# Start-up loads and gain transposes, HGRN level products, head order of the score and value products, and idle-time transposes around the router

A Trainium2 kernel in raw Bass, reviewed for correctness before it was run.

## The reference

~~~python
import jax, jax.numpy as jnp
from jax import lax
import numpy as np
D_MODEL = 1024
BATCH = 1
SEQ = 256
DEPTH = 2
CHUNK = 64
QBLOCK = 128
HG_HEADS = 4
HG_DK = 128
HG_DV = 128
HG_WIDTH = HG_HEADS * HG_DK
SA_HEADS = 8
SA_DH = 64
SA_WIDTH = SA_HEADS * SA_DH
SA_LATENT = 128
IDX_HEADS = 4
IDX_DIM = 64
TOPK_MAX = 256
SB_HEADS = 8
SB_DH = 64
SB_WIDTH = SB_HEADS * SB_DH
N_BRANCH = 3
BRANCH_WIDTH = 512
D_FF = 2816
N_EXPERTS = 8
TOP_K_EXPERTS = 2
D_FF_EXPERT = 2816
N_DENSE = (DEPTH + 1) // 2
N_MOE = DEPTH // 2
PLE_DIM = 256
EPS = 1e-6
IN_SPLITS = (HG_WIDTH, HG_WIDTH, HG_HEADS * HG_DV, HG_HEADS * HG_DV,
             SA_WIDTH, SA_LATENT, IDX_HEADS * IDX_DIM, IDX_DIM, IDX_HEADS,
             SB_WIDTH, SB_WIDTH, SB_WIDTH, N_BRANCH * D_MODEL)
IN_WIDTH = sum(IN_SPLITS)
kernel_name = "hybrid_hgrn2_dsa_stickbreak_moe_block"
F32 = jnp.float32
def rmsnorm(x, g):
    xf = x.astype(F32)
    y = xf * lax.rsqrt(jnp.mean(xf * xf, axis=-1, keepdims=True) + EPS)
    return (y * g.astype(F32)).astype(x.dtype)
def hgrn2_mixer(q_in, f_in, i_in, g_in, lb, onorm):
    B, S, _ = q_in.shape
    nC = S // CHUNK
    lbf = lb.astype(F32)
    fpre = f_in.astype(F32)
    q = jax.nn.silu(q_in.astype(F32))
    log_f = jnp.log(lbf + (1.0 - lbf) * jax.nn.sigmoid(fpre))
    k = (1.0 - lbf) * jax.nn.sigmoid(-fpre)
    v = i_in.astype(F32)
    def to_chunks(t, d):
        return t.reshape(B, nC, CHUNK, HG_HEADS, d).transpose(1, 0, 3, 2, 4)
    causal = jnp.tril(jnp.ones((CHUNK, CHUNK), dtype=bool))[None, None, :, :, None]
    def step(state, inp):
        qc, kc, vc, lfc = inp
        b = jnp.cumsum(lfc, axis=2)
        diff = b[:, :, :, None, :] - b[:, :, None, :, :]
        decay = jnp.exp(jnp.where(causal, diff, -jnp.inf))
        scores = jnp.einsum('bhtd,bhsd,bhtsd->bhts', qc, kc, decay)
        o = jnp.einsum('bhts,bhsv->bhtv', scores, vc) + \
            jnp.einsum('bhtd,bhdv->bhtv', qc * jnp.exp(b), state)
        b_last = b[:, :, -1:, :]
        state = jnp.exp(b_last[:, :, 0, :])[..., None] * state + \
            jnp.einsum('bhsd,bhsv->bhdv', kc * jnp.exp(b_last - b), vc)
        return state, o
    state0 = jnp.zeros((B, HG_HEADS, HG_DK, HG_DV), F32)
    _, o = lax.scan(step, state0, (to_chunks(q, HG_DK), to_chunks(k, HG_DK),
                                   to_chunks(v, HG_DV), to_chunks(log_f, HG_DK)))
    o = o.transpose(1, 0, 3, 2, 4).reshape(B, S, HG_HEADS, HG_DV)
    o = rmsnorm(o, onorm).reshape(B, S, HG_HEADS * HG_DV)
    o = o * jax.nn.silu(g_in.astype(F32))
    return o.astype(q_in.dtype)
def dsa_mixer(q_in, c_in, iq_in, ik_in, iw_in, cnorm, wk, wv):
    B, S, _ = q_in.shape
    nb = S // QBLOCK
    topk = min(TOPK_MAX, S // 4)
    c = rmsnorm(c_in, cnorm)
    k = c @ wk
    v = c @ wv
    q = q_in.reshape(B, S, SA_HEADS, SA_DH)
    iq = iq_in.reshape(B, S, IDX_HEADS, IDX_DIM)
    ik = ik_in.astype(F32)
    iw = iw_in * (IDX_HEADS ** -0.5)
    kchunk = jnp.arange(S) // CHUNK
    gather = jax.vmap(lambda t, idx: t[idx])
    def blocks(t):
        return t.reshape((B, nb, QBLOCK) + t.shape[2:]).swapaxes(0, 1)
    def attend(blk):
        qb, iqb, iwb, qchunk = blk
        isc = jnp.einsum('bthd,bsd->bths', iqb.astype(F32), ik)
        isc = jnp.einsum('bths,bth->bts', jax.nn.relu(isc), iwb.astype(F32))
        adm = kchunk[None, :] <= qchunk[:, None]
        isc = jnp.where(adm[None], isc, -jnp.inf)
        _, sel = lax.top_k(isc, topk)
        valid = kchunk[sel] <= qchunk[None, :, None]
        k_sel = gather(k, sel).astype(F32)
        v_sel = gather(v, sel).astype(F32)
        logits = jnp.einsum('bthd,btkd->bthk', qb.astype(F32), k_sel) * (SA_DH ** -0.5)
        logits = jnp.where(valid[:, :, None, :], logits, -jnp.inf)
        w = jax.nn.softmax(logits, axis=-1)
        return jnp.einsum('bthk,btkd->bthd', w, v_sel)
    qchunks = (jnp.arange(S) // CHUNK).reshape(nb, QBLOCK)
    o = lax.map(attend, (blocks(q), blocks(iq), blocks(iw), qchunks))
    o = o.swapaxes(0, 1).reshape(B, S, SA_WIDTH)
    return o.astype(q_in.dtype)
def stick_breaking_mixer(q_in, k_in, v_in):
    B, S, _ = q_in.shape
    q = q_in.reshape(B, S, SB_HEADS, SB_DH).astype(F32)
    k = k_in.reshape(B, S, SB_HEADS, SB_DH).astype(F32)
    v = v_in.reshape(B, S, SB_HEADS, SB_DH).astype(F32)
    scale = SB_DH ** -0.5
    outs = []
    for j in range(S // QBLOCK):
        start = j * QBLOCK
        end = start + QBLOCK
        z = jnp.einsum('bthd,bshd->bhts', q[:, start:end], k[:, :end]) * scale
        t_pos = start + jnp.arange(QBLOCK)
        s_pos = jnp.arange(end)
        strict = s_pos[None, :] < t_pos[:, None]
        log_keep = jnp.where(strict, jax.nn.log_sigmoid(-z), 0.0)
        after = lax.cumsum(log_keep, axis=3, reverse=True) - log_keep
        A = jnp.where(strict, jnp.exp(jax.nn.log_sigmoid(z) + after), 0.0)
        outs.append(jnp.einsum('bhts,bshd->bthd', A, v[:, :end]))
    o = jnp.concatenate(outs, axis=1).reshape(B, S, SB_WIDTH)
    return o.astype(q_in.dtype)
def swiglu(v, wg, wu, wd):
    return (jax.nn.silu(v @ wg) * (v @ wu)) @ wd
def moe_swiglu(v, router, wg, wu, wd):
    logits = (v @ router).astype(F32)
    top_val, top_idx = lax.top_k(logits, TOP_K_EXPERTS)
    top_w = jax.nn.softmax(top_val, axis=-1)
    combine = jnp.sum(jax.nn.one_hot(top_idx, N_EXPERTS, dtype=F32) * top_w[..., None], axis=-2)
    combine = combine.astype(v.dtype)
    y = jnp.zeros_like(v)
    for e in range(N_EXPERTS):
        y = y + combine[..., e:e + 1] * swiglu(v, wg[e], wu[e], wd[e])
    return y
def setup_inputs(seed: int = 0) -> dict:
    key = jax.random.key(seed)
    ks = jax.random.split(key, 24)
    D = D_MODEL
    def nrm(k, shape, fan_in):
        return jax.random.normal(k, shape, F32) * (fan_in ** -0.5)
    def gain(k, shape):
        return 1.0 + 0.02 * jax.random.normal(k, shape, F32)
    return {
        "x": jax.random.normal(ks[0], (BATCH, SEQ, D), F32),
        "p": jax.random.normal(ks[1], (DEPTH, BATCH, SEQ, PLE_DIM), F32),
        "lb_param": 0.1 * jax.random.normal(ks[2], (DEPTH, HG_WIDTH), F32),
        "norm_mix": gain(ks[3], (DEPTH, D)),
        "w_in": nrm(ks[4], (DEPTH, D, IN_WIDTH), D),
        "hg_onorm": gain(ks[5], (DEPTH, HG_DV)),
        "sa_cnorm": gain(ks[6], (DEPTH, SA_LATENT)),
        "sa_wk": nrm(ks[7], (DEPTH, SA_LATENT, SA_DH), SA_LATENT),
        "sa_wv": nrm(ks[8], (DEPTH, SA_LATENT, SA_DH), SA_LATENT),
        "w_branch": nrm(ks[9], (DEPTH, N_BRANCH, BRANCH_WIDTH, D), BRANCH_WIDTH),
        "w_out": nrm(ks[10], (DEPTH, D, D), D),
        "norm_ffn": gain(ks[11], (DEPTH, D)),
        "dense_wg": nrm(ks[12], (N_DENSE, D, D_FF), D),
        "dense_wu": nrm(ks[13], (N_DENSE, D, D_FF), D),
        "dense_wd": nrm(ks[14], (N_DENSE, D_FF, D), D_FF),
        "moe_router": nrm(ks[15], (N_MOE, D, N_EXPERTS), D),
        "moe_wg": nrm(ks[16], (N_MOE, N_EXPERTS, D, D_FF_EXPERT), D),
        "moe_wu": nrm(ks[17], (N_MOE, N_EXPERTS, D, D_FF_EXPERT), D),
        "moe_wd": nrm(ks[18], (N_MOE, N_EXPERTS, D_FF_EXPERT, D), D_FF_EXPERT),
        "norm_ple": gain(ks[19], (DEPTH, D)),
        "ple_gate": nrm(ks[20], (DEPTH, D, D), D),
        "ple_proj": nrm(ks[21], (DEPTH, PLE_DIM, D), PLE_DIM),
        "norm_final": gain(ks[22], (D,)),
    }
def reference(x, p, lb_param, norm_mix, w_in, hg_onorm, sa_cnorm, sa_wk, sa_wv, w_branch,
              w_out, norm_ffn, dense_wg, dense_wu, dense_wd, moe_router, moe_wg, moe_wu,
              moe_wd, norm_ple, ple_gate, ple_proj, norm_final):
    B, S, D = x.shape
    lb_sm = jax.nn.softmax(lb_param.astype(F32), axis=0)
    lb_all = jnp.cumsum(lb_sm, axis=0) - lb_sm[0:1]
    split_points = np.cumsum(np.array(IN_SPLITS))[:-1]
    h = x
    for i in range(DEPTH):
        u = rmsnorm(h, norm_mix[i])
        z = u @ w_in[i]
        (hq, hf, hi, hg, sq, sc, iq, ik, iw, bq, bk, bv, gz) = jnp.split(z, split_points, axis=-1)
        a = hgrn2_mixer(hq, hf, hi, hg, lb_all[i], hg_onorm[i])
        b = dsa_mixer(sq, sc, iq, ik, iw, sa_cnorm[i], sa_wk[i], sa_wv[i])
        c = stick_breaking_mixer(bq, bk, bv)
        branches = jnp.stack([a, b, c], axis=2)
        proj = jnp.einsum('bsnw,nwd->bsnd', branches, w_branch[i])
        gates = jax.nn.sigmoid(gz.astype(F32)).reshape(B, S, N_BRANCH, D).astype(proj.dtype)
        merged = jnp.sum(gates * proj, axis=2)
        h = h + merged @ w_out[i]
        v = rmsnorm(h, norm_ffn[i])
        if i % 2 == 0:
            j = i // 2
            h = h + swiglu(v, dense_wg[j], dense_wu[j], dense_wd[j])
        else:
            j = i // 2
            h = h + moe_swiglu(v, moe_router[j], moe_wg[j], moe_wu[j], moe_wd[j])
        ple_g = jax.nn.sigmoid((rmsnorm(h, norm_ple[i]) @ ple_gate[i]).astype(F32)).astype(h.dtype)
        h = h + ple_g * (p[i] @ ple_proj[i])
    return rmsnorm(h, norm_final)
_drawn_inputs = setup_inputs
def setup_inputs(seed=0):
    import zlib
    import numpy as np
    out = dict(_drawn_inputs(seed))
    spreads = {}
    factors = {'lb_param': 5.36,
     'hg_onorm': 3.237,
     'sa_cnorm': 3.633,
     'norm_ple': 6.096,
     'norm_final': 2.832}
    for name, (base, spread) in spreads.items():
        noise = np.random.default_rng([zlib.crc32(name.encode()), seed]).standard_normal(out[name].shape)
        drawn = base * np.exp(spread * noise) if base else spread * noise
        out[name] = __import__('jax').numpy.asarray(drawn.astype(out[name].dtype))
    for name, factor in factors.items():
        out[name] = (out[name] * factor).astype(out[name].dtype)
    return out
~~~

## The kernel before

This version passed the check below.

Parts that the change does not touch are left out, as marked.

~~~python
import concourse.bass as bass
from concourse import mybir
from contextlib import ExitStack
P = 128
SEQ, D = 256, 1024
DEPTH = 2
NT = SEQ // P
KC = D // P
WIDTH = 512
HG_H, SA_H, SB_H, DH, IDX_H = 4, 8, 8, 64, 4
TOPK = 64
FF = 2816
FS = 256
NS = FF // FS
NE = 8
PLE = 256
EPS = 1e-6
SCALE = DH ** -0.5
GRAN = 4 * 512
RAW = 4
RAW_MOE = 6
WR = 3
REPLACED = -3.0e38
MASKED = -1.0e30
COLS = dict(bq=3012, bk=3524, bv=4036, sq=2048, sx=2560, hq=0, hf=512, hi=1024, hg=1536, gz=4548)
SLICES = [(COLS[n], 452 if n == "sx" else 512) for n in ("bq", "bk", "sx", "bv", "sq", "hq", "hf", "hi", "hg")]
BRANCHES = (2, 1, 0)
SLICES += [(COLS["gz"] + n * D + half * 512, 512) for n in BRANCHES for half in range(2)]
NZ = len(SLICES)
IN_ORDER = [(0, 0), (1, 0), (0, 1), (1, 1)] + [(s, q) for s in range(2, NZ) for q in range(2)]
SLICE_DONE = {g: s for g, (s, q) in enumerate(IN_ORDER) if q == 1}
PLE_ORDER = ["proj"] + [(half, q) for half in range(2) for q in range(2)]
T_BANKS = dict(mix=(2, 6), merged=(4, 6), ffn=(4, 6), moe=(4, 6), ple=(0, 4))
DOWN = (0, 4)
PROJ, GATE = (2, 6), (0, 4)
G_BR = 2 * NZ
G_OUT = G_BR + 6
G_FF = G_OUT + 4
# ... lines 39 to 41 left out
PER_E = 3 * NS
N_MOE = NE * PER_E
def build(nc, x, p, lb_param, norm_mix, w_in, hg_onorm, sa_cnorm, sa_wk, sa_wv, w_branch, w_out,
# ... lines 45 to 48 left out
    ALU, ACT, AX = mybir.AluOpType, mybir.ActivationFunctionType, mybir.AxisListType
    ctx = ExitStack()
    with ctx:
        def sb(name, cols, dt=f32):
            return ctx.enter_context(nc.sbuf_tensor(name, [P, cols], dt))
        def sem(name):
            return ctx.enter_context(nc.semaphore(name))
# ... lines 56 to 58 left out
        ARENA = RAW * GRAN + 18688
# ... lines 60 to 75 left out
        v_dram = nc.dram_tensor("v_rows", (SEQ, D), f32).ap()
        ps = ctx.enter_context(nc.psum_tensor("ps", [P, 8 * 512], f32))
# ... lines 78 to 81 left out
        WORK = RAW * GRAN
        ZHG = WORK + 6144
        T = ZHG + 4096
        def wk(off, n):
            return arena[:, off:off + n]
        def zs(i, t, n=512):
            base = WORK + (2 * i + t) * 512 if i < 5 else ZHG + (2 * (i - 5) + t) * 512
            if i >= 9:
# ... lines 90 to 104 left out
        def rstd(r, t=None):
            o = (2, 105)[r % 2]
            return small[:, o:o + 2] if t is None else small[:, o + t:o + t + 1]
        last_ss = small[:, 107:111]
        css, crstd = small[:, 4:6], small[:, 6:8]
        hss, hrstd = small[:, 8:16], small[:, 16:24]
        mx, nmx = small[:, 24:40], small[:, 40:56]
        sums, rsums = small[:, 56:72], small[:, 72:88]
        top8, iwh, zero = small[:, 88:96], small[:, 96:104], small[:, 104:105]
        consts, x_landed, p_landed, layer_consts = sem("consts"), sem("x_landed"), sem("p_landed"), sem("layer_consts")
        gains_landed, gains_turned, gains_ready, gain_row_landed = (sem("gains_landed"), sem("gains_turned"),
                                                                    sem("gains_ready"), sem("gain_row_landed"))
        landed = [sem(f"raw_landed{i}") for i in range(RAW)]
        moe_landed = [sem(f"moe_raw_landed{i}") for i in range(RAW_MOE)]
        pool_consts, pool_chain, dve_chain = sem("pool_consts"), sem("pool_chain"), sem("dve_chain")
        lb_shifted, lb_exp, lb_done = sem("lb_shifted"), sem("lb_exp"), sem("lb_done")
        hi_ready, lo_ready, gemm_done = sem("hi_ready"), sem("lo_ready"), sem("gemm_done")
        acc_out_act, acc_out_dve = sem("acc_out_act"), sem("acc_out_dve")
        squares, rstd_ready, u_ready = sem("squares"), sem("rstd_ready"), sem("u_ready")
# ... lines 124 to 183 left out
        ORDER = [("up", 0, 0), ("up", 0, 1)]
# ... lines 185 to 203 left out
        AT = {4: [0], 5: [1, 2], 6: [3], 7: [4, 5], 8: [6, 7], 9: [8, 9], 10: [10], 11: [11], 12: [12], 13: [13], 14: [14],
              15: [15], 17: [16], 18: [17], 19: [18], 20: [19, 20]}
        AT.update({g: [g] for g in range(21, 33)})
        N_STEPS = 33
        LEVEL0 = 22
        AT_DVE = dict(AT)
        AT_DVE.update({16: [16], 17: [], 18: [17], 19: []})
        ACT_STEPS = [0, 4, 5, 6, 7, 8, 9, 10, 11, 12, 16, 17, 18, 19, 20, 21, 31, 32]
        DVE_STEPS = [0, 2, 3, 4, 7, 9, 10, 11, 14, 15, 16, 17, 19, 20, 21] + list(range(22, 33))
        def upto(steps, layer, i):
            return layer * len(steps) + sum(s <= i for s in steps)
        A_BR, A_OUT = NZ, NZ + 6
        ACT_OUT = list(range(NZ))
        DVE_OUT = [0, 1, 2, 3, 4, 6, 7, 8] + list(range(A_BR, A_OUT))
        def h_ready(layer, stage, half):
            return 6 * layer + 2 * ("out", "ffn", "ple").index(stage) + half + 1
        QT, KT, K0, K1, BETA, SCAN = T, T + 1024, T + 2048, T + 3072, T + 4096, T + 7168
        SQT, IQT, IKT, CT, KT2, VD = T, WORK, WORK + 512, T + 1792, T + 2048, T + 2304
        PB, PT0, PT1 = T + 4096, T + 7168, (T, T + 2944)
        ISC, RELU = (WORK + 5120, WORK + 5248), (WORK + 5504, WORK + 1024)
        HQ, HK, HF, HS, HACC, HCROSS, HSG, HGS = (T, T + 1024, T + 2048, T + 3072, T + 4096, T + 5120, T + 5632,
                                                  T + 6656)
        HX = (ZHG, ZHG + 1024)
        PNAT = T + 7936
        SA_PARTS = [(8, 128, 0, 0), (4, 256, 1024, 8), (4, 256, 2048, 12)]
        DSIL, DFF = T, T + 512
# ... lines 230 to 237 left out
        LOGITS, COMB, SEL, POS = T, T + 32, T + 64, T + 96
        TOP, GAP = T + 128, T + 160
        VO, FFTO = T + 3072, T + 4096
        SIL, FFN_, CPN, CSB, Y = T + 256, T + 512, T + 768, T + 1024, T + 1536
        y_hi, y_lo_, place_t = ahi[:, 0:D], alo[:, 0:D], ahi[:, D:D + 512]
        VT = T + 3072
        XN = T + 4096
        XG, FFT = 2048, 4096
        PT = (4096, XG)
        def blocks(ap, m):
            return ap.rearrange("p (b two m) -> p b two m", two=2, m=m)
        def width_of(n):
# ... lines 250 to 260 left out
        def halves(a, ring, w):
            return [a[:, ring * GRAN + 1024 * i:ring * GRAN + 1024 * (i + 1)]
                    .rearrange("p (c f) -> p c f", c=2)[:, :, 0:w] for i in range(2)]
        def head_place(i, heads):
            return (i % 2) * (heads // 2) + (i // 2) % (heads // 2)
        def sa_out(dst, tile, par, first):
# ... lines 267 to 270 left out
        N_ALL = M0 + N_MOE + 5
        def constants_of(layer):
            return [(cnorm[:, :], sa_cnorm[layer].partition_broadcast(P))] + \
                [(dst[:, i * DH:(i + 1) * DH], src) for dst, src in ((wk2, sa_wk[layer]), (wv2, sa_wv[layer]))
                 for i in range(2)]
        def overflow(eng):
            eng.wait_ge(pos_ready, 1)
            return eng.If(eng.value_load(biggest[0:1, 0:1]) > P)
        @block.sync
        def _(sp):
            def split(n):
                sp.wait_ge(lo_ready, 2 * (n + 1))
            for t in range(NT):
                sp.dma_start(h[:, t * D:(t + 1) * D], x[0, t * P:(t + 1) * P, :]).then_inc(x_landed, 16)
            for n in range(M0):
                if RAW <= n < RAW + DEPTH:
                    i = n - RAW
                    sp.dma_start(lbp[:, i * HG_H:(i + 1) * HG_H], lb_param[i].rearrange("(h d) -> d h", d=P),
                                 allow_slow_non_contiguous=True).then_inc(consts, 16)
                if RAW + DEPTH <= n < RAW + DEPTH + 3:
                    i = 2 * (n - RAW - DEPTH)
                    for dst, src in constants_of(0)[i:i + 2]:
                        sp.dma_start(dst, src).then_inc(layer_consts, 16)
                if n == L1:
                    sp.dma_start(router[:, :].rearrange("p (c e) -> p c e", e=NE),
# ... lines 296 to 298 left out
                for src, how, w in granule(n // L1, n % L1):
                    sp.dma_start(place(n % RAW, how, w), src).then_inc(landed[n % RAW], 16)
            split(M0 - 1)
            sp.wait_ge(at_ready, 4 * 6)
            for m in range(N_MOE):
                split(M0 + m - RAW_MOE)
# ... lines 305 to 309 left out
                for src, how, w in ff_granule(m % PER_E, up, moe_wg, moe_wu, down):
                    sp.dma_start(place(m % RAW_MOE, how, w), src).then_inc(moe_landed[m % RAW_MOE], 16)
            for q in range(5):
                m = N_MOE + q
                split(M0 + m - RAW_MOE)
                for src, how, w in granule(1, G_PLE0 + q):
                    sp.dma_start(place(m % RAW_MOE, how, w), src).then_inc(moe_landed[m % RAW_MOE], 16)
            split(M0 + N_MOE - 1)
            with overflow(sp):
                with sp.Fori(0, NE) as e:
                    with sp.Fori(0, NS) as j:
# ... lines 321 to 325 left out
                        for q in range(3):
                            sp.wait_ge(o_used, e * (3 * NS + 1) + j * 3 + q + 1)
                            for src, how, w in ff_granule((0, 1, PER_E - 1)[q], over_up, moe_wg, moe_wu, over_down):
                                sp.dma_start(place(RAW_MOE - 1, how, w), src).then_inc(o_landed, 16)
            for t in range(NT):
                sp.wait_ge(out_scaled[t], 1)
                sp.dma_start(out[0, t * P:(t + 1) * P, :], u_nat(t)).then_inc(stored, 16)
            sp.wait_ge(stored, 16 * NT)
        @block.gpsimd
        def _(pool):
# ... lines 336 to 415 left out
        def _(act):
# ... lines 417 to 458 left out
            def sb_sigmoids(part, first):
                keep, beta = wk(K0 if part != 1 else K1, 1024), wk(BETA + 1024 * part, 1024)
                nc.scalar.activation(keep, bank(first, 1024), ACT.Sigmoid, scale=-SCALE).then_inc(sb_sig, 1)
                nc.scalar.activation(beta, bank(first, 1024), ACT.Sigmoid, scale=SCALE).then_inc(sb_sig, 1)
            def exps(layer, part):
# ... lines 464 to 470 left out
            def mixer(layer, i):
                if i <= 21 and i != 13 or i >= 31:
                    act.wait_ge(pe_step, layer * N_STEPS + i + 1)
                if i == 0:
                    act.wait_ge(pool_consts, 5)
                    copy(wk(QT, 1024), bank(4, 1024)).then_inc(act_step, 1)
                elif i in (1, 2, 3):
                    if i == 3:
                        act.wait_ge(dve_step, upto(DVE_STEPS, layer, 2))
                    sb_sigmoids(i - 1, 6 if i == 2 else 4)
                elif i in (4, 6, 8):
                    if i == 4:
                        act.wait_ge(dve_step, upto(DVE_STEPS, layer, 3))
                    dst, first = {4: (K1, 6), 6: (QT, 4), 8: (KT, 6)}[i]
                    copy(wk(dst, 1024), bank(first, 1024)).then_inc(act_step, 1)
# ... lines 486 to 520 left out
                elif i == 31:
                    nc.scalar.activation(wk(HSG, 1024), bank(6, 1024), ACT.Square).then_inc(act_step, 1)
                elif i == 32:
                    nc.scalar.activation(ahi[:, 4096:5120], bank(4, 1024), ACT.Copy, scale=onorm(layer)).then_inc(act_step, 1)
            def ffT_hi(s):
                o = FFT + 256 * (s % 2)
                nc.scalar.activation(ahi[:, o:o + 256], bank(4, 256), ACT.Copy).then_inc(m_thi, 1)
            for i, src in enumerate((norm_mix, norm_ffn, norm_ple)):
                act.dma_start(gain_rows[2 * KC * i:2 * KC * (i + 1), :], src.rearrange("i (c k) -> (i c) k", k=P))\
                    .then_inc(gains_landed, 16)
            act.dma_start(gain_rows[6 * KC:6 * KC + DEPTH, :], hg_onorm).then_inc(gains_landed, 16)
            for layer in range(DEPTH):
                base = layer * L1
                if layer == 0:
                    act.wait_ge(pool_consts, 2)
                    copy(lbt[:, 12:13], ident[:, 0:1])
                    act.wait_ge(gains_ready, 1)
                    hi_of_transposes("mix", 0, 0)
                    convert(0)
                    convert(1)
                    hi_of_transposes("mix", 1, 0)
                    convert(2)
                    norm_squares(x_landed, 32)
                for g in range(G_OUT):
                    if g in SLICE_DONE:
                        s = SLICE_DONE[g]
                        act.wait_ge(gemm_done, base + g + 1)
                        if s == 0:
                            act.wait_ge(rstd_ready, 3 * layer + 1)
                        b = 2 * (s % 2)
                        if s == 5:
                            for t in range(NT):
# ... lines 553 to 557 left out
                        else:
                            if s == 9:
                                act.wait_ge(pe_step, layer * N_STEPS + 12)
                                act.wait_ge(dve_step, upto(DVE_STEPS, layer, 11))
                            if s == 14:
                                act.wait_ge(dve_step, upto(DVE_STEPS, layer, 16))
                            for t in range(NT):
                                last = nc.scalar.activation(zs(s, 0, 1024)[:, t * 512:(t + 1) * 512], bank(b + t), ACT.Sigmoid,
# ... lines 566 to 579 left out
                    if layer == 1 and g == 0:
                        norm_squares(h_half, h_ready(0, "ple", 1))
                act.wait_ge(dve_step, upto(DVE_STEPS, layer, 32))
                act.dma_start(wk(PNAT, NT * PLE).rearrange("p (t f) -> p t f", t=NT),
                              p[layer, 0].rearrange("(t q) f -> q t f", q=P)).then_inc(p_landed, 16)
                if layer == 1:
                    load_gain_row(norm_ffn[1])
# ... lines 587 to 606 left out
                else:
                    act.wait_ge(h_half, h_ready(1, "out", 1))
                    square_of(0)
                    for c in range(4, 6):
# ... lines 611 to 719 left out
        def _(dve):
            V = nc.vector
# ... lines 722 to 813 left out
            def mixer(layer, i):
# ... lines 815 to 821 left out
                if i == 0:
                    V.tensor_copy(wk(KT, 1024), bank(6, 1024)).then_inc(dve_step, 1)
                elif i in (2, 3, 4):
                    sb_scan(layer, i - 2)
                elif i == 7:
# ... lines 827 to 829 left out
                    dve.wait_ge(act_step, upto(ACT_STEPS, layer, 7))
                    index_scores(layer, 0).then_inc(dve_step, 1)
                elif i == 9:
                    dve.wait_ge(act_step, upto(ACT_STEPS, layer, 9))
                    index_scores(layer, 1).then_inc(dve_step, 1)
                    dve.wait_ge(dve_step, upto(DVE_STEPS, layer, 9))
                    select_top(0, 2)
                elif i == 10:
                    dve.wait_ge(act_step, upto(ACT_STEPS, layer, 10))
                    lo_of(alo[:, 2048:3072], bank(4, 1024), ahi[:, 2048:3072]).then_inc(dve_step, 1)
                    dve.wait_ge(c_rstd, layer + 1)
                    dve.wait_ge(layer_consts, 80 * (layer + 1))
                    for t in range(NT):
                        c = zs(2, t)[:, 0:P]
# ... lines 844 to 847 left out
                elif i == 11:
                    V.tensor_copy(wk(CT, 256), bank(4, 256)).then_inc(dve_step, 1)
                    select_top(0, 3)
                    link(select_done(0))
# ... lines 852 to 854 left out
                elif i == 14:
                    select_top(1, 3)
                    select_done(1).then_inc(dve_step, 1)
                elif i == 15:
                    dve.wait_ge(dve_step, upto(DVE_STEPS, layer, 14))
                    sa_logits(layer, 1, 4)
                    sa_normalise(layer, 0).then_inc(dve_step, 1)
                elif i == 16:
                    sa_logits(layer, 2, 6)
                    sa_normalise(layer, 1).then_inc(dve_step, 1)
                elif i == 17:
                    sa_normalise(layer, 2).then_inc(dve_step, 1)
                elif i in (19, 20):
                    dve.wait_ge(act_step, upto(ACT_STEPS, layer, i))
                    for par in range(2):
                        o, s = sa_out(alo, i - 19, par, 6 if i == 19 else 4)
                        last = lo_of(o, s, sa_out(ahi, i - 19, par, 6)[0])
                    last.then_inc(dve_step, 1)
                    V.memset(wk(HACC if i == 19 else HS, 1024), 0.0 if i == 19 else 1.0)
                elif i == 21:
                    dve.wait_ge(lb_done, 1)
                    dve.wait_ge(pool_consts, 5)
                    for k in range(2):
                        dve.wait_ge(hg_sig, 2 * layer + k + 1)
                        for hh in range(HG_H):
# ... lines 880 to 883 left out
                            else:
                                a = wk(HK + hh * SEQ, SEQ)
                                last = V.tensor_scalar(a, a, oml[:, j:j + 1], None, ALU.mult)
                    last.then_inc(dve_step, 1)
                    dve.wait_ge(dve_step, upto(DVE_STEPS, layer, 21))
                    dve.wait_ge(act_step, upto(ACT_STEPS, layer, 21))
                elif i < 30:
                    level = i - LEVEL0
                    if level > 0:
                        hg_grow(1 << (level - 1))
                    hg_build(level)
                    acc = wk(HACC, 1024).rearrange("p (a t) -> p a t", t=P)
                    V.copy_predicated(acc, masks[:, level * P:(level + 1) * P].unsqueeze(1).broadcast_to([P, 8, P]),
                                      bank(4 if level % 2 == 0 else 6, 1024).rearrange("p (a t) -> p a t", t=P))\
                        .then_inc(dve_step, 1)
                    if level == 0:
                        dve.wait_ge(hg_gsig, layer + 1)
                        V.tensor_tensor(wk(ZHG + 3072, 1024), wk(ZHG + 3072, 1024), wk(HGS, 1024), ALU.mult).then_inc(hg_gs, 1)
                    dve.wait_ge(dve_step, upto(DVE_STEPS, layer, i))
                elif i == 30:
                    V.tensor_copy(wk(HCROSS, 512), bank(4)).then_inc(dve_step, 1)
                elif i == 31:
                    dve.wait_ge(act_step, upto(ACT_STEPS, layer, 31))
                    V.reduce_sum(hss, wk(HSG, 1024).rearrange("p (a v) -> p a v", v=P), AX.X).then_inc(hg_ss, 1)
# ... lines 908 to 910 left out
                    dve.wait_ge(hg_rstd, layer + 1)
                    V.tensor_tensor(o, o, hrstd.unsqueeze(2).broadcast_to([P, 8, P]), ALU.mult).then_inc(dve_step, 1)
                elif i == 32:
                    dve.wait_ge(act_step, upto(ACT_STEPS, layer, 32))
                    V.scalar_tensor_tensor(out=alo[:, 4096:5120], in0=bank(4, 1024), scalar=onorm(layer),
                                           in1=ahi[:, 4096:5120].bitcast(f32), op0=ALU.mult, op1=ALU.subtract).then_inc(dve_step, 1)
            def add_to_h(out_view, psum_view):
                return V.tensor_tensor(out_view, out_view, psum_view, ALU.add)
# ... lines 919 to 921 left out
            def lower_bounds():
                dve.wait_ge(consts, 32)
                l0, l1 = lbp[:, 0:HG_H], lbp[:, HG_H:2 * HG_H]
                link(V.tensor_tensor(lbt[:, 8:12], l0, l1, ALU.max))
# ... lines 926 to 931 left out
                link(V.tensor_tensor(lbt[:, 4:8], lbt[:, 4:8], lbt[:, 12:16], ALU.mult))
                V.tensor_tensor(lb[:, 0:4], lbt[:, 0:4], lbt[:, 0:4], ALU.subtract)
                link(V.tensor_tensor(lb[:, 4:8], lbt[:, 0:4], lbt[:, 4:8], ALU.add))
                link(V.tensor_tensor(lb[:, 4:8], lb[:, 4:8], lbt[:, 0:4], ALU.subtract))
                V.tensor_scalar(oml[:, :], lb[:, :], -1.0, 1.0, ALU.mult, ALU.add).then_inc(lb_done, 1)
            for layer in range(DEPTH):
                base = layer * L1
                if layer == 0:
                    dve.wait_ge(gains_turned, 1)
                    V.tensor_copy(gains[:, :], bank(4, 6 * KC + DEPTH)).then_inc(gains_ready, 1)
                    dve.wait_ge(gains_ready, 1)
                    lo_of_transposes("mix", 0, 0)
                    convert(0)
                    convert(1)
                    lo_of_transposes("mix", 1, 0)
                    convert(2)
                for g in range(G_OUT):
                    if g in SLICE_DONE and SLICE_DONE[g] < 9 and SLICE_DONE[g] != 5:
                        s = SLICE_DONE[g]
                        dve.wait_ge(gemm_done, base + g + 1)
                        if s == 0:
                            dve.wait_ge(rstd_ready, 3 * layer + 1)
                        V.tensor_scalar(zs(s, 1, SLICES[s][1]), bank(2 * (s % 2) + 1, SLICES[s][1]), rstd(3 * layer, 1), None,
                                        ALU.mult).then_inc(acc_out_dve, 1)
                    if g >= G_BR:
                        bi, half = (g - G_BR) // 2, (g - G_BR) % 2
# ... lines 958 to 982 left out
                def add_out(half):
                    dve.wait_ge(gemm_done, base + G_OUT + 2 * half + 2)
                    a = A_OUT + half
                    add_to_h(h_half_of(half), bank(2 * (a % 2), 1024).rearrange("p (t f) -> p t f", t=NT)).then_inc(h_half, 1)
                add_out(0)
                convert(base + G_OUT + 1 + WR)
# ... lines 989 to 992 left out
                def times_gain(half):
                    dve.wait_ge(gain_row_landed, 16)
                    dve.wait_ge(h_half, h_ready(1, "out", half))
                    V.tensor_tensor(wk(ZHG + 1024, 2 * D).rearrange("p (t f) -> p t f", t=NT)[:, :, half * 512:half * 512 + 512],
                                    h_half_of(half), gain_row[:, half * 512:half * 512 + 512].unsqueeze(1)
                                    .broadcast_to([P, NT, 512]), ALU.mult).then_inc(hg_natural, 1)
                if layer == 0:
                    lo_of_p()
# ... lines 1001 to 1198 left out
            dve.wait_ge(rstd_ready, 3 * DEPTH + 1)
            V.tensor_scalar(u_nat(0), u_nat(0), rstd(3 * DEPTH, 0), None, ALU.mult).then_inc(out_scaled[0], 1)
        @block.tensor
        def _(pe):
            TE = nc.tensor
# ... lines 1204 to 1208 left out
            def split_ready(n, half):
                pe.wait_ge(lo_ready, 2 * n + half + 1)
            def narrow(n, ring, a_base, chunk, outs, w, a_pitch=SEQ, first=False, last=False, operand=None, between=None):
                for half in range(2):
                    if half == 1 and between is not None:
# ... lines 1214 to 1262 left out
            evens = [0]
            def head_rows(i):
                return slice(DH * (i % 2), DH * (i % 2) + DH)
            def after_act(layer, i):
                pe.wait_ge(act_step, upto(ACT_STEPS, layer, i))
            def after_dve(layer, i):
                pe.wait_ge(dve_step, upto(DVE_STEPS, layer, i))
            def rows_products(q_off, k_off, heads, tile, first, one_bank=False):
                n = P * (tile + 1)
                for k, i in sorted((head_place(i, len(heads)), i) for i in heads):
                    r = head_rows(i)
                    q = q_off + (i // 2) * SEQ + tile * P
                    ko = k_off(i)
                    last = TE.matmul(bank(first, n, k * n), arena[r, q:q + P], arena[r, ko:ko + n],
                                     start=True, stop=True)
                    if one_bank and k == len(heads) // 2 - 1:
                        evens[0] += 1
                        last.then_inc(even_heads, 1)
                        pe.wait_ge(even_heads, evens[0])
# ... lines 1282 to 1286 left out
            def mixer(layer, i):
# ... lines 1288 to 1321 left out
                    after_act(layer, 5)
                    last = rows_products(IQT, lambda n: IKT, range(4), 0, 7, one_bank=True)
                elif i == 9:
                    after_act(layer, 6)
                    last = rows_products(IQT, lambda n: IKT, range(4), 1, 4)
                elif i == 10:
                    after_act(layer, 9)
                    pe.wait_ge(acc_out_act, upto(ACT_OUT, layer, 3))
                    pe.wait_ge(acc_out_dve, upto(DVE_OUT, layer, 3))
                    for n in range(SB_H):
                        o = bank(4, SEQ, (n // 2) * SEQ)[head_rows(n)]
                        v = [zs(3, t)[:, n * DH:(n + 1) * DH] for t in range(NT)]
                        TE.matmul(o[:, 0:P], v[0], wk(K1 + head_place(n, 8) * P, P), start=True, stop=True)
                        at1 = (QT if n < 4 else KT) + head_place(n, 4) * SEQ
                        TE.matmul(o[:, P:SEQ], v[0], wk(at1, P), start=True, stop=False)
                        last = TE.matmul(o[:, P:SEQ], v[1], wk(at1 + P, P), start=False, stop=True)
                elif i == 11:
                    after_act(layer, 10)
                    after_dve(layer, 10)
                    pe.wait_ge(c_ready, layer + 1)
                    pe.wait_ge(acc_out_act, upto(ACT_OUT, layer, 4))
                    pe.wait_ge(acc_out_dve, upto(DVE_OUT, layer, 4))
                    for t in range(NT):
                        for c in range(4):
                            TE.transpose(bank(6, P, c * SEQ + t * P), zs(4, t)[:, c * P:(c + 1) * P], ident[:, :])
                        last = TE.transpose(bank(4, P, t * P), zs(2, t)[:, 0:P], ident[:, :])
                elif i == 12:
                    after_act(layer, 11)
                    after_dve(layer, 11)
                    pe.wait_ge(layer_consts, 80 * (layer + 1))
                    TE.matmul(bank(6, SEQ), wk2[:, :], wk(CT, SEQ), start=True, stop=True)
                    for t in range(NT):
# ... lines 1354 to 1387 left out
                elif i == 22:
                    after_dve(layer, 21)
                    after_act(layer, 21)
                    for k in range(8):
                        last = TE.matmul(bank(4, P, k * P), wk(HK + k * P, P), wk(HQ + k * P, P), start=True, stop=True)
                elif i < 30:
                    level = i - 23
                    pe.wait_ge(hg_x, 8 * layer + level + 1)
                    after_dve(layer, i - 2)
                    for k in range(8):
                        xs = wk(HX[level % 2] + k * P, P)
                        last = TE.matmul(bank(6 if level % 2 == 0 else 4, P, k * P), xs, xs, start=True, stop=True)
                elif i == 30:
                    pe.wait_ge(hg_x, 8 * layer + 8)
                    after_dve(layer, 28)
                    for k in range(HG_H):
                        xs = HX[1] + k * SEQ
                        last = TE.matmul(bank(4, P, k * P), wk(xs, P), wk(xs + P, P), start=True, stop=True)
                elif i == 31:
                    after_dve(layer, 30)
                    for k in range(HG_H):
                        v = [zs(7, t)[:, k * P:(k + 1) * P] for t in range(NT)]
                        TE.matmul(bank(6, P, k * P), wk(HACC + 2 * k * P, P), v[0], start=True, stop=True)
                        TE.matmul(bank(7, P, k * P), wk(HCROSS + k * P, P), v[0], start=True, stop=False)
                        last = TE.matmul(bank(7, P, k * P), wk(HACC + (2 * k + 1) * P, P), v[1], start=False, stop=True)
                elif i == 32:
                    after_dve(layer, 31)
                    for k in range(HG_H):
                        for t in range(NT):
                            last = TE.transpose(bank(4, P, k * SEQ + t * P), wk(HGS + t * 512 + k * P, P), ident[:, :])
                last.then_inc(pe_step, 1)
            def keep_busy(n):
                for _ in range(n):
                    last = TE.transpose(bank(5, P), ident[:, :], ident[:, :])
                return last
            pe.wait_ge(pool_consts, 2)
            keep_busy(16)
            pe.wait_ge(gains_landed, 64)
            rows = 6 * KC + DEPTH
            TE.transpose(bank(4, rows), gain_rows[0:rows, :], ident[0:rows, 0:rows]).then_inc(gains_turned, 1)
            pe.wait_ge(x_landed, 32)
            for half in range(2):
                transpose_h("mix", half)
            keep_busy(24)
            for layer in range(DEPTH):
                base = layer * L1
                for g in range(G_OUT):
                    n = base + g
                    if g < G_BR:
                        s, q = IN_ORDER[g]
                        if q == 0:
                            acc_free(layer, s)
                        narrow(n, n % WR, 0, 4 * q, accs(layer, s, SLICES[s][1]), SLICES[s][1],
                               first=q == 0, last=q == 1,
                               operand=at_split(layer, "mix", q) if s == 0 else None)
                        if layer == 1 and g == 0:
                            pe.wait_ge(h_half, h_ready(0, "ple", 1))
                            transpose_h("mix", 1)
                    else:
                        k = g - G_BR
                        if k % 2 == 0:
                            after_act(layer, (10, 20, 32)[k // 2])
                            after_dve(layer, (10, 20, 32)[k // 2])
                        acc_free(layer, A_BR + k)
                        def merged(half):
                            pe.wait_ge(merged_ready, 2 * layer + half + 1)
                            transpose_half("merged", half, lambda c, t: zs(9 + c // 4, t)[:, (c % 4) * P:(c % 4 + 1) * P])
                        narrow(n, n % WR, 2048 + 1024 * (k // 2), 0, accs(layer, A_BR + k, 512), 512,
# ... lines 1456 to 1458 left out
                def turn_p():
                    pe.wait_ge(p_landed, 16 * (layer + 1))
                    for c in range(2):
                        for t in range(NT):
# ... lines 1463 to 1465 left out
                for g in range(G_OUT, G_FF):
# ... lines 1467 to 1474 left out
                    if g == G_OUT + 2:
                        pe.wait_ge(h_half, h_ready(layer, "out", 0))
                        transpose_h("ffn" if layer == 0 else "moe", 0)
                if layer == 0:
                    def rest_of_h():
                        pe.wait_ge(pt_lo, 1)
                        pe.wait_ge(h_half, h_ready(0, "out", 1))
                        transpose_h("ffn", 1)
                    def turn_ff(i):
# ... lines 1484 to 1491 left out
                    for k, (kind, j, q) in enumerate(ORDER):
# ... lines 1493 to 1500 left out
                        else:
# ... lines 1502 to 1507 left out
                            else:
                                for half, done in ((0, down_half), (1, gemm_done)):
                                    by_half(n, n % WR, 2048 + 512 * (j % 2), half, [bank(DOWN[half] + t) for t in range(NT)],
                                            False, True).then_inc(done, 1)
                        if i is not None and i < NS - 1:
                            turn_ff(i)
                else:
# ... lines 1515 to 1520 left out
                        return last
                    pe.wait_ge(vt_act, 4)
                    router_products(range(4))
                    pe.wait_ge(h_half, h_ready(1, "out", 1))
                    transpose_h("moe", 1)
                    pe.wait_ge(vt_act, 6)
                    router_products(range(4, 6))
                    pe.wait_ge(vt_dve, 2)
                    router_products(range(6, 8)).then_inc(router_done, 1)
                    pe.wait_ge(sel_ready, 1)
                    s0, s1 = wk(SEL, NE), wk(SEL + 16, NE)
                    TE.matmul(bank(1, NE, 0), later[:, :], s0, start=True, stop=True)
                    TE.matmul(bank(1, NE, 8), ones[:, :], s0, start=True, stop=False)
                    TE.matmul(bank(1, NE, 8), later[:, :], s1, start=False, stop=True).then_inc(pos_done, 1)
                    TE.matmul(bank(4, NE), ones[:, :], s0, start=True, stop=False)
                    TE.matmul(bank(4, NE), ones[:, :], s1, start=False, stop=True).then_inc(total_done, 1)
                    def gather(half, ready, onehot_value, done):
                        pe.wait_ge(ready, onehot_value)
                        for c in range(4):
                            for t in range(NT):
                                o = bank(6 + half, P, c * P)
                                vc = t * D + (4 * half + c) * P
                                TE.matmul(o, ahi[:, vc:vc + P], psel[:, t * P:(t + 1) * P], start=t == 0, stop=False)
                                last = TE.matmul(o, alo[:, vc:vc + P], psel[:, t * P:(t + 1) * P], start=False, stop=t == 1)
                        last.then_inc(done, 1)
                    def tokens_of_slots():
# ... lines 1547 to 1701 left out
_INS = ["x", "p", "lb_param", "norm_mix", "w_in", "hg_onorm", "sa_cnorm", "sa_wk", "sa_wv", "w_branch", "w_out",
        "norm_ffn", "dense_wg", "dense_wu", "dense_wd", "moe_router", "moe_wg", "moe_wu", "moe_wd", "norm_ple",
        "ple_gate", "ple_proj", "norm_final"]
def kernel(**inputs):
# ... lines 1706 to 1711 left out
    for name in _INS:
        a = _np.ascontiguousarray(inputs[name])
        arrays[f"in_{name}"] = a
        args.append(nc.dram_tensor(f"in_{name}", a.shape, _mybir.dt.from_np(a.dtype), kind="ExternalInput").ap())
    args.append(nc.dram_tensor("out_h", (1, SEQ, D), _mybir.dt.float32, kind="ExternalOutput").ap())
# ... lines 1717 to 1720 left out
~~~

## The change

The change shortens the tensor engine's waits. The input is loaded by column halves and the norm gains are turned in two steps, so the first projection starts without waiting for the second half of x. Each HGRN level from DVE's level 1 on multiplies and merges only the odd (query) blocks, which halves the product columns there. Even and odd heads are issued alternately so they can share the array, and dummy transposes into a free bank keep the engine busy around the router.

~~~diff
--- before.py
+++ after.py
@@ -110,9 +110,10 @@
         hss, hrstd = small[:, 8:16], small[:, 16:24]
         mx, nmx = small[:, 24:40], small[:, 40:56]
         sums, rsums = small[:, 56:72], small[:, 72:88]
         top8, iwh, zero = small[:, 88:96], small[:, 96:104], small[:, 104:105]
-        consts, x_landed, p_landed, layer_consts = sem("consts"), sem("x_landed"), sem("p_landed"), sem("layer_consts")
+        consts, p_landed, layer_consts = sem("consts"), sem("p_landed"), sem("layer_consts")
+        x_half, first_gain = [sem("x_landed0"), sem("x_landed1")], sem("first_gain_landed")
         gains_landed, gains_turned, gains_ready, gain_row_landed = (sem("gains_landed"), sem("gains_turned"),
                                                                     sem("gains_ready"), sem("gain_row_landed"))
         landed = [sem(f"raw_landed{i}") for i in range(RAW)]
         moe_landed = [sem(f"moe_raw_landed{i}") for i in range(RAW_MOE)]
@@ -279,11 +280,13 @@
         @block.sync
         def _(sp):
             def split(n):
                 sp.wait_ge(lo_ready, 2 * (n + 1))
-            for t in range(NT):
-                sp.dma_start(h[:, t * D:(t + 1) * D], x[0, t * P:(t + 1) * P, :]).then_inc(x_landed, 16)
             for n in range(M0):
+                if n < 2:
+                    for t in range(NT):
+                        o = t * D + 512 * n
+                        sp.dma_start(h[:, o:o + 512], x[0, t * P:(t + 1) * P, 512 * n:512 * n + 512]).then_inc(x_half[n], 16)
                 if RAW <= n < RAW + DEPTH:
                     i = n - RAW
                     sp.dma_start(lbp[:, i * HG_H:(i + 1) * HG_H], lb_param[i].rearrange("(h d) -> d h", d=P),
                                  allow_slow_non_contiguous=True).then_inc(consts, 16)
@@ -526,9 +529,9 @@
                 o = FFT + 256 * (s % 2)
                 nc.scalar.activation(ahi[:, o:o + 256], bank(4, 256), ACT.Copy).then_inc(m_thi, 1)
             for i, src in enumerate((norm_mix, norm_ffn, norm_ple)):
                 act.dma_start(gain_rows[2 * KC * i:2 * KC * (i + 1), :], src.rearrange("i (c k) -> (i c) k", k=P))\
-                    .then_inc(gains_landed, 16)
+                    .then_inc(first_gain if i == 0 else gains_landed, 16)
             act.dma_start(gain_rows[6 * KC:6 * KC + DEPTH, :], hg_onorm).then_inc(gains_landed, 16)
             for layer in range(DEPTH):
                 base = layer * L1
                 if layer == 0:
@@ -539,9 +542,11 @@
                     convert(0)
                     convert(1)
                     hi_of_transposes("mix", 1, 0)
                     convert(2)
-                    norm_squares(x_landed, 32)
+                    act.wait_ge(x_half[0], 32)
+                    norm_squares(x_half[1], 32)
+                    act.wait_ge(gains_ready, 2)
                 for g in range(G_OUT):
                     if g in SLICE_DONE:
                         s = SLICE_DONE[g]
                         act.wait_ge(gemm_done, base + g + 1)
@@ -891,12 +896,20 @@
                     level = i - LEVEL0
                     if level > 0:
                         hg_grow(1 << (level - 1))
                     hg_build(level)
-                    acc = wk(HACC, 1024).rearrange("p (a t) -> p a t", t=P)
-                    V.copy_predicated(acc, masks[:, level * P:(level + 1) * P].unsqueeze(1).broadcast_to([P, 8, P]),
-                                      bank(4 if level % 2 == 0 else 6, 1024).rearrange("p (a t) -> p a t", t=P))\
-                        .then_inc(dve_step, 1)
+                    keep = masks[:, level * P:(level + 1) * P]
+                    if level == 0:
+                        V.copy_predicated(wk(HACC, 1024).rearrange("p (a t) -> p a t", t=P),
+                                          keep.unsqueeze(1).broadcast_to([P, 8, P]),
+                                          bank(4, 1024).rearrange("p (a t) -> p a t", t=P)).then_inc(dve_step, 1)
+                    else:
+                        m = 1 << (level - 1)
+                        b = 64 // m
+                        acc = wk(HACC, 1024).rearrange("p (a b two m) -> p a b two m", a=8, two=2, m=m)[:, :, :, 1, :]
+                        V.copy_predicated(acc, blocks(keep, m)[:, :, 1, :].unsqueeze(1).broadcast_to([P, 8, b, m]),
+                                          bank(4 if level % 2 == 0 else 6).rearrange("p (a b m) -> p a b m", a=8, m=m))\
+                            .then_inc(dve_step, 1)
                     if level == 0:
                         dve.wait_ge(hg_gsig, layer + 1)
                         V.tensor_tensor(wk(ZHG + 3072, 1024), wk(ZHG + 3072, 1024), wk(HGS, 1024), ALU.mult).then_inc(hg_gs, 1)
                     dve.wait_ge(dve_step, upto(DVE_STEPS, layer, i))
@@ -937,15 +950,18 @@
             for layer in range(DEPTH):
                 base = layer * L1
                 if layer == 0:
                     dve.wait_ge(gains_turned, 1)
-                    V.tensor_copy(gains[:, :], bank(4, 6 * KC + DEPTH)).then_inc(gains_ready, 1)
+                    V.tensor_copy(gains[:, 0:2 * KC], bank(4, 2 * KC)).then_inc(gains_ready, 1)
                     dve.wait_ge(gains_ready, 1)
                     lo_of_transposes("mix", 0, 0)
                     convert(0)
                     convert(1)
+                    dve.wait_ge(gains_turned, 2)
+                    V.tensor_copy(gains[:, 2 * KC:], bank(4, 4 * KC + DEPTH, 64 + 2 * KC)).then_inc(gains_ready, 1)
                     lo_of_transposes("mix", 1, 0)
                     convert(2)
+                    dve.wait_ge(gains_ready, 2)
                 for g in range(G_OUT):
                     if g in SLICE_DONE and SLICE_DONE[g] < 9 and SLICE_DONE[g] != 5:
                         s = SLICE_DONE[g]
                         dve.wait_ge(gemm_done, base + g + 1)
@@ -1268,9 +1284,10 @@
             def after_dve(layer, i):
                 pe.wait_ge(dve_step, upto(DVE_STEPS, layer, i))
             def rows_products(q_off, k_off, heads, tile, first, one_bank=False):
                 n = P * (tile + 1)
-                for k, i in sorted((head_place(i, len(heads)), i) for i in heads):
+                placed = [(head_place(i, len(heads)), i) for i in heads]
+                for k, i in sorted(placed) if one_bank else placed:
                     r = head_rows(i)
                     q = q_off + (i // 2) * SEQ + tile * P
                     ko = k_off(i)
                     last = TE.matmul(bank(first, n, k * n), arena[r, q:q + P], arena[r, ko:ko + n],
@@ -1327,15 +1344,21 @@
                 elif i == 10:
                     after_act(layer, 9)
                     pe.wait_ge(acc_out_act, upto(ACT_OUT, layer, 3))
                     pe.wait_ge(acc_out_dve, upto(DVE_OUT, layer, 3))
-                    for n in range(SB_H):
-                        o = bank(4, SEQ, (n // 2) * SEQ)[head_rows(n)]
-                        v = [zs(3, t)[:, n * DH:(n + 1) * DH] for t in range(NT)]
-                        TE.matmul(o[:, 0:P], v[0], wk(K1 + head_place(n, 8) * P, P), start=True, stop=True)
-                        at1 = (QT if n < 4 else KT) + head_place(n, 4) * SEQ
-                        TE.matmul(o[:, P:SEQ], v[0], wk(at1, P), start=True, stop=False)
-                        last = TE.matmul(o[:, P:SEQ], v[1], wk(at1 + P, P), start=False, stop=True)
+                    for pair in range(SB_H // 2):
+                        two = []
+                        for n in (2 * pair, 2 * pair + 1):
+                            at1 = (QT if n < 4 else KT) + head_place(n, 4) * SEQ
+                            two.append((bank(4, SEQ, pair * SEQ)[head_rows(n)],
+                                        [zs(3, t)[:, n * DH:(n + 1) * DH] for t in range(NT)],
+                                        wk(K1 + head_place(n, 8) * P, P), at1))
+                        for o, v, w0, at1 in two:
+                            TE.matmul(o[:, 0:P], v[0], w0, start=True, stop=True)
+                        for o, v, w0, at1 in two:
+                            TE.matmul(o[:, P:SEQ], v[0], wk(at1, P), start=True, stop=False)
+                        for o, v, w0, at1 in two:
+                            last = TE.matmul(o[:, P:SEQ], v[1], wk(at1 + P, P), start=False, stop=True)
                 elif i == 11:
                     after_act(layer, 10)
                     after_dve(layer, 10)
                     pe.wait_ge(c_ready, layer + 1)
@@ -1393,11 +1416,13 @@
                 elif i < 30:
                     level = i - 23
                     pe.wait_ge(hg_x, 8 * layer + level + 1)
                     after_dve(layer, i - 2)
+                    m = 1 << level
                     for k in range(8):
                         xs = wk(HX[level % 2] + k * P, P)
-                        last = TE.matmul(bank(6 if level % 2 == 0 else 4, P, k * P), xs, xs, start=True, stop=True)
+                        last = TE.matmul(bank(6 if level % 2 == 0 else 4, 64, k * 64).rearrange("p (b m) -> p b m", m=m), xs,
+                                         blocks(xs, m)[:, :, 1, :], start=True, stop=True)
                 elif i == 30:
                     pe.wait_ge(hg_x, 8 * layer + 8)
                     after_dve(layer, 28)
                     for k in range(HG_H):
@@ -1415,21 +1440,22 @@
                     for k in range(HG_H):
                         for t in range(NT):
                             last = TE.transpose(bank(4, P, k * SEQ + t * P), wk(HGS + t * 512 + k * P, P), ident[:, :])
                 last.then_inc(pe_step, 1)
-            def keep_busy(n):
+            def keep_busy(n, b=5):
                 for _ in range(n):
-                    last = TE.transpose(bank(5, P), ident[:, :], ident[:, :])
-                return last
+                    TE.transpose(bank(b, P), ident[:, :], ident[:, :])
             pe.wait_ge(pool_consts, 2)
             keep_busy(16)
-            pe.wait_ge(gains_landed, 64)
             rows = 6 * KC + DEPTH
-            TE.transpose(bank(4, rows), gain_rows[0:rows, :], ident[0:rows, 0:rows]).then_inc(gains_turned, 1)
-            pe.wait_ge(x_landed, 32)
-            for half in range(2):
-                transpose_h("mix", half)
-            keep_busy(24)
+            pe.wait_ge(first_gain, 16)
+            TE.transpose(bank(4, 2 * KC), gain_rows[0:2 * KC, :], ident[0:2 * KC, 0:2 * KC]).then_inc(gains_turned, 1)
+            pe.wait_ge(x_half[0], 32)
+            transpose_h("mix", 0)
+            keep_busy(8)
+            pe.wait_ge(gains_landed, 48)
+            pe.wait_ge(gains_ready, 1)
+            TE.transpose(bank(4, rows, 64), gain_rows[0:rows, :], ident[0:rows, 0:rows]).then_inc(gains_turned, 1)
             for layer in range(DEPTH):
                 base = layer * L1
                 for g in range(G_OUT):
                     n = base + g
@@ -1439,11 +1465,16 @@
                             acc_free(layer, s)
                         narrow(n, n % WR, 0, 4 * q, accs(layer, s, SLICES[s][1]), SLICES[s][1],
                                first=q == 0, last=q == 1,
                                operand=at_split(layer, "mix", q) if s == 0 else None)
-                        if layer == 1 and g == 0:
-                            pe.wait_ge(h_half, h_ready(0, "ple", 1))
+                        if g == 0:
+                            if layer == 0:
+                                pe.wait_ge(x_half[1], 32)
+                            else:
+                                pe.wait_ge(h_half, h_ready(0, "ple", 1))
                             transpose_h("mix", 1)
+                        if layer == 0 and g == 1:
+                            pe.wait_ge(gains_ready, 2)
                     else:
                         k = g - G_BR
                         if k % 2 == 0:
                             after_act(layer, (10, 20, 32)[k // 2])
@@ -1526,15 +1557,17 @@
                     pe.wait_ge(vt_act, 6)
                     router_products(range(4, 6))
                     pe.wait_ge(vt_dve, 2)
                     router_products(range(6, 8)).then_inc(router_done, 1)
+                    keep_busy(14, 0)
                     pe.wait_ge(sel_ready, 1)
                     s0, s1 = wk(SEL, NE), wk(SEL + 16, NE)
                     TE.matmul(bank(1, NE, 0), later[:, :], s0, start=True, stop=True)
                     TE.matmul(bank(1, NE, 8), ones[:, :], s0, start=True, stop=False)
                     TE.matmul(bank(1, NE, 8), later[:, :], s1, start=False, stop=True).then_inc(pos_done, 1)
                     TE.matmul(bank(4, NE), ones[:, :], s0, start=True, stop=False)
                     TE.matmul(bank(4, NE), ones[:, :], s1, start=False, stop=True).then_inc(total_done, 1)
+                    keep_busy(10, 0)
                     def gather(half, ready, onehot_value, done):
                         pe.wait_ge(ready, onehot_value)
                         for c in range(4):
                             for t in range(NT):
~~~

## The check

The check is the build for the chip, then a run in the instruction-level simulator with its race detector on. The run must end, and the outputs must be finite and agree with the reference within bounds. The ways it can end:

A. it passes
B. a data race: two accesses to the same memory (SBUF, PSUM or DRAM) that nothing orders, a PSUM bank conflict among them
C. a semaphore race: a wait that different increments can meet, or an increment or clear that is not ordered with a wait and can change what the wait sees
D. deadlock or hang: instructions wait on each other for ever, whether the build finds the cycle, the simulator stops, or the run times out
E. NaN or inf turns up in an output or on the way
F. wrong values: finite, but they differ from the reference by more than the check allows
G. a read of memory that was never written or still holds another tile's data, or an access out of bounds
H. the build refuses the kernel: no space, an operand or instruction that the hardware rules do not allow, or a check of the builder such as low-precision accumulation
I. the chip stops the program with an error

## The review, before the run

**Input halves.** `sp` issues two DMAs per half, each adding 16, so `wait_ge(x_half[0], 32)` needs both token tiles. `transpose_h("mix", 0)` needs columns 0–511, which is what `o = t * D + 512 * n` loads for n = 0. ACT waits for both halves before the squares. PE waits for `x_half[1]` before transposing half 1. Later DVE updates of `h` follow through `gemm_done`.

**Gains.** `first_gain` receives one DMA (16) and `gains_landed` three (48). The first transpose fills bank 4 columns 0–15, and DVE copies them as `gains[:, 0:2 * KC]`, which covers the mix gains of both layers.

The second transpose writes columns 64–113 after `pe.wait_ge(gains_ready, 1)`, so the first read is over. DVE reads 34 columns from 64 + 16 = 80, the width of `gains[:, 2 * KC:]`. PE's next shown use of bank 4 is mixer step 0, after g = 4. PE has by then waited `gains_ready >= 2` after g = 1. ACT and DVE both wait for 2 in layer 0, before `for g in range(G_OUT)`.

**Start-up cycle.** PE g = 0 needs the split of mix half 0 and `convert(0)`. ACT and DVE do both before they ask for half 1. DVE's wait for `gains_turned` 2 is met by a transpose that PE issues before g = 0. g = 1 needs `convert(1)`, which precedes that wait. No cycle. Half 1 goes to banks 6 and 7 while slice 0's groups are open in banks 0 and 1, as layer 1 already did.

**HGRN levels.** DVE level L uses m = 1 << (L−1). PE step 22 + L computes level L−1, so m is the same and the bank agrees (6 for odd L, 4 for even). Columns are queries, as step 22 (`HK` stationary, `HQ` moving) and step 30 (first tile stationary, second moving) show. Only odd blocks of `xs` are therefore needed as moving columns.

Eight products of 64 columns fill one bank, and DVE reads exactly those 512. All three `copy_predicated` operands are `[P, 8, b, m]`, three free dimensions, consistent with a three-operand 3-D layout. At m = 1 and m = 64 the counts remain 512. Bank reuse keeps `after_dve(layer, i - 2)`.

**Row-tile order.** The Trainium skill's PSUM page says different row tiles may not write one bank together. With 8 heads × 128 columns, even heads have places 0–3 (first bank) and odd heads 4–7 (second). With 4 heads × 256, even heads take places 0–1 and odd 2–3; `range(4, 8)` gives the same. The 4 × 128 case fits one bank and keeps sorting plus `even_heads`. The last matmul is still the highest odd head.

**Step 10.** Two accumulation groups are now open in one bank, one on partitions 0–63 and the other on 64–127. The PSUM page bounds a start's clear to the written quadrants. The odd head's `start=True` leaves the even head's bits set, so the closing products add. No other start touches those quadrants in between.

**Dummy transposes in bank 0.** This deserves the least trust because `router_products` is not shown. Output half 1 has a = 22, hence banks 0–1, read by `add_out(1)`. PE waits `h_ready(1, "out", 1)` before reaching `keep_busy(14, 0)`. The first `router_products(range(4))` runs before that wait, while banks 0–1 may still hold output half 1. Transposes occupy 4–7, so the logits should be in banks 2–3. Positions use bank 1 and totals bank 4. Bank 0 has no pending reader.

**Smaller points.** `keep_busy` no longer returns an instruction, and no shown caller uses one. Two semaphores are added net. The numerics drop only masked products.

Chances: A 88, B 3, C 1, D 1, E 1, F 2, G 1, H 3, I 0.

Forecast: A

## The result

The version passed the check. It also gave the right result on a Trainium2 chip.

## Which parts matter

Each of these was run through the same check:

- the change without its part at lines 1272 to 1337 (from `for k, i in sorted((head_place(i, len(heads)), i) for i in heads):`) of the kernel before: passed the check

## Why

The version passed the check and gave the right result on the chip. The run with the part at lines 1272 to 1337 left out also passed. That part covers the head order in `rows_products` and in step 10, so both the old and the new order pass the check. The other parts were not run separately, and none of the slips named below was run.

**Two-step gains.** The first transpose fills bank 4 columns 0–15, and DVE copies them. PE waits with `pe.wait_ge(gains_ready, 1)` before writing columns 64–113 of the same bank, so no read and write overlap there. DVE then reads 34 columns from 64 + 16 = 80, which are rows 16–49 of `gain_rows`. Starting at 64 instead would shift every later gain by 16 columns and give wrong values. PE's `pe.wait_ge(gains_ready, 2)` after g = 1 keeps bank 4 untouched until that copy is over.

**Start-up order.** In DVE's code, `dve.wait_ge(gains_turned, 2)` stands after `convert(1)` and before the low parts of mix half 1. In PE's code, the second gain transpose stands before the layer loop, so it depends on no later conversion. If it stood behind g = 2, which is `(0, 1)` and consumes half 1, PE would wait for DVE's half 1 while DVE waited for PE's transpose.

**Input halves.** Each semaphore in `x_half` gets two increments of 16, one per token tile, and every wait asks for 32. ACT takes both waits before the squares. A wait for 16 could be met by one tile alone, or by partial completions of both.

**HGRN levels.** PE at step i uses `m = 1 << level` with level i − 23. DVE uses `1 << (level - 1)` with level i − 22, so m is the same. PE writes eight runs of 64 columns, 512 in all, in bank 6 or 4, and DVE reads that one bank with the same parity. Reuse is held by `after_dve(layer, i - 2)`. Taking block 0 instead of 1 on either side would merge the wrong queries. That the skipped columns were masked rests on the mask layout, whose code is left out above. The passing values support it.

**Alternating heads.** Even heads read partitions 0–63 and odd heads 64–127, which are different row tiles. `head_place` puts even heads in the first bank and odd heads in the second, both for 8 × 128 and for 4 × 256 columns. The 4 × 128 case shares one bank and keeps `sorted(placed) if one_bank`, together with the `even_heads` wait. Without that guard, two row tiles could write one bank with no wait between them.

**Step 10.** Two groups are open at once in one bank. `head_rows(n)` puts them on partitions 0–63 and 64–127, so each start clears bits only in its own quadrants. Had both heads of a pair shared quadrants, the two groups could not both have been open with a start of their own.

**Dummy transposes.** Output half 1 has a = 21 + 1 = 22, hence banks 0–1. PE waits for `h_ready(1, "out", 1)` before `keep_busy(14, 0)`, so `add_out(1)` has read bank 0. Positions are in bank 1 and totals in bank 4. Bank 1 would have been a bad choice for `keep_busy(10, 0)`, because the positions are released to their reader just before it. The body of `router_products` is left out. The clean race check supports its logits lying outside bank 0.

## On a chip

By the Trainium skill's page "PSUM — Partial Sum Buffer", two row tiles writing one bank and quadrant can raise an error on silicon or silently give wrong sums. Here the chip run gave the right result, which agrees with the separate banks in the code.

## The review in hindsight

The forecast was right. Two steps carried most of it. The first was working out `head_place` for both shapes, so that alternating row tiles land in different banks while the 4 × 128 case stays sorted. The second was noting that step 10's two open groups lie in different quadrants. The run with those orders put back also passed, but it exercised the old orders and so does not test these two arguments; the pass of the full change and the chip run fit them.

The gain columns (64 + 16 = 80), the start-up order and the bank parity of the HGRN levels were worked out from the printed lines.

One step was thinner than the rest: "The numerics drop only masked products." The review showed that columns are queries, but took it for granted that each level's mask, from DVE's level 1 on, is zero on the even query blocks. The mask code is left out above, so this should have been marked as an inference. For bank 0 the review did mark the gap, saying that `router_products` is not shown and inferring where its logits lie.

## What to carry to other kernels

When matmuls are reordered so that parts of the array can work together, work out the bank and quadrant of every output: different row tiles that may run together need a wait or an explicit drain between them if they write one bank and quadrant, and two accumulation groups open in one bank, each with its own start, need different quadrants. When one wait is split into several, count each semaphore's increments. Then place every new wait in code order against the work that its producer needs first. When filler instructions write a bank, name the last reader of that bank and the line that orders the two.
